# A change to a kernel

A Trainium2 kernel in raw Bass. Each change is traced through the code before it is run; then its result is given, and at the end why.

## The inputs

From the reference program:

~~~python
D_MODEL = 1024
BATCH = 1
SEQ = 512
DEPTH = 2
N_EVEN = (DEPTH + 1) // 2
N_ODD = DEPTH // 2
GDN_HEAD_DIM = 128
GDN_WIDTH = D_MODEL // 2
GDN_HEADS = GDN_WIDTH // GDN_HEAD_DIM
CONV_K = 4
CHUNK = 64
S5_WIDTH = D_MODEL - GDN_WIDTH
S5_GROUP = 16
S5_GROUPS = S5_WIDTH // S5_GROUP
S5_STATE = 64
SB_HEAD_DIM = 128
SB_HEADS = D_MODEL // SB_HEAD_DIM
QBLOCK = 128
FFN_HIDDEN = -(-8 * D_MODEL // (3 * 256)) * 256
EVEN_IN = 4 * GDN_WIDTH + 2 * GDN_HEADS + S5_WIDTH
NORM_EPS = 1e-6
kernel_name = "hybrid_gdn_s5_stickbreak_adaln"
~~~

The reference program's inputs, by name, type and shape:

~~~text
x: float32 [1, 512, 1024]
c: float32 [1, 1024]
ada_w: float32 [2, 1024, 6144]
ada_b: float32 [2, 6144]
norm_mix_w: float32 [2, 1024]
norm_ffn_w: float32 [2, 1024]
ffn_w_in: float32 [2, 1024, 5632]
ffn_w_out: float32 [2, 2816, 1024]
hy_w_in: float32 [1, 1024, 2568]
hy_conv_w: float32 [1, 4, 1536]
hy_a_log: float32 [1, 4]
hy_dt_bias: float32 [1, 4]
hy_head_norm_w: float32 [1, 128]
s5_lam_re: float32 [1, 32, 64]
s5_lam_im: float32 [1, 32, 64]
s5_log_dt: float32 [1, 32]
s5_b_re: float32 [1, 32, 64, 16]
s5_b_im: float32 [1, 32, 64, 16]
s5_c_re: float32 [1, 32, 16, 64]
s5_c_im: float32 [1, 32, 16, 64]
s5_d: float32 [1, 512]
s5_glu_w: float32 [1, 512, 512]
s5_glu_b: float32 [1, 512]
hy_w_out: float32 [1, 1024, 1024]
sb_w_in: float32 [1, 1024, 3072]
sb_w_out: float32 [1, 1024, 1024]
final_norm_w: float32 [1024]
~~~

## The kernel

This version passes the check below. Parts that the changes do not touch are left out, as marked.

~~~python
from contextlib import ExitStack
import numpy as np
import concourse.bass as bass
from concourse import mybir
F32 = mybir.dt.float32
F32R = mybir.dt.float32r
I32 = mybir.dt.int32
ALU = mybir.AluOpType
ACT = mybir.ActivationFunctionType
AX = mybir.AxisListType
P = 128
T = 512
D = 1024
KT = D // P
TT = T // P
F = 2816
# ... lines 17 to 20 left out
G, GH, GP = 32, 16, 64
PAIRS = G // 2
SC = 8
# ... lines 24 to 34 stand in the diff
              ("u", "w"), ("s0",), ("ws1",), ("s1",), ("ws2",), ("s2",), ("ws3",)]
GDN_AT = {}
for _stage in GDN_STAGES:
# ... lines 38 to 50 left out
def trunk(nc, x, c, ada_w, ada_b, norm_mix_w, norm_ffn_w, ffn_w_in, ffn_w_out, hy_w_in, hy_conv_w,
# ... lines 52 to 55 left out
    with ctx:
        base = -(-nc.sbuf_base // 64) * 64
        def at(name, offset, shape, dt=F32):
            return nc.alloc_sbuf_tensor_at(name, shape, dt, offset=base + round(offset * KB))
        h = at("h", 0, [P, KT, T])
        raw = [at(f"raw{s}", 16 + 8 * s, [P, 2048]) for s in range(2)]
        whi = [at(f"whi{s}", 32 + 8 * s, [P, 2048], F32R) for s in range(2)]
        wlo = [at(f"wlo{s}", 48 + 8 * s, [P, 2048], F32R) for s in range(2)]
        hn_hi = at("hn_hi", 64, [P, KT, T], F32R)
        hn_lo = at("hn_lo", 80, [P, KT, T], F32R)
# ... lines 66 to 71 stand in the diff
        norm_fold = at("norm_fold", 180.5, [P, KT + 1, 16])
        x_tok = at("x_tok", 64, [P, TT, D])
        x_sq = at("x_sq", 154, [P, TT, D])
        x_n = at("x_n", 120, [P, KT, T])
# ... lines 76 to 135 left out
        ones_r, tril_r = at("ones_r", 117, [P, P], F32R), at("tril_r", 117.5, [P, P], F32R)
        ident_r, below_r = at("ident_r", 118, [P, P], F32R), at("below_r", 118.5, [P, P], F32R)
        out_tok = at("out_tok", 64, [P, TT, D])
# ... lines 139 to 143 left out
        ident, ones, triu, tril, below = (small(n, [P, P])
                                          for n in ("ident", "ones", "triu", "tril", "below"))
        bd_lower = small("bd_lower", [P, P])
        level = [small(f"level{i}", [P, P]) for i in range(3)]
        tmp = [small(f"tmp{i}", [P, T]) for i in range(2)]
        S = at("S", 194.5, [P, NH, P])
        sq = small("sq", [P, T])
        skip = at("skip", 194.5, [GH, G, GH])
        sq_sum = small("sq_sum", [P, T])
# ... lines 153 to 155 left out
        vb = small("vb", [P, 93])
        ada_bias = small("ada_bias", [P, 96])
        mod = small("mod", [P, 96])
        c_col, c_act = small("c_col", [P, 8]), small("c_act", [P, 8])
        n_scale = small("n_scale", [P, KT])
        cst = small("cst", [P, 2])
        shift_bias = small("shift_bias", [P, 2])
# ... lines 163 to 184 left out
        root_row = diag[:, :, :].rearrange("p c i -> p (c i)")
# ... lines 186 to 191 left out
        CONV, NMIX, NFFN, NFIN, GLUB, HNW = 0, 48, 64, 80, 88, 92
        banks = ctx.enter_context(nc.psum_tensor("banks", [P, 8, T], F32))
        bank = [banks[:, i, :] for i in range(8)]
        flat = banks[:, :, :].rearrange("p b t -> p (b t)")
# ... lines 196 to 199 left out
        raw_in = [sem(f"raw{s}_loaded") for s in range(2)]
        hi_done, lo_done = sem("weights_hi_done"), sem("weights_lo_done")
        block_done, block_free = sem("block_done"), sem("block_free")
# ... lines 203 to 206 left out
        vec_t, vec_ready, c_ready = sem("vectors_turned"), sem("vectors_ready"), sem("c_ready_then_mod_folded")
        x_t, x_done = sem("x_turned"), sem("x_copied")
        xn_tok, xn_t, xn_done = sem("x_normed"), sem("x_normed_turned"), sem("x_normed_copied")
        ada0_ld = [sem(f"ada0_loaded{s}") for s in range(2)]
        first_ld = [sem(f"ada_first{g}_loaded") for g in range(8)]
        ba_rows, ba_copied = sem("ba_rows_summed"), sem("ba_rows_and_decay_rates")
        ada1_ld = [sem(f"ada1_loaded{s}") for s in range(2)]
        gate_ld = [sem(f"ada_gate{s}_loaded") for s in range(2)]
# ... lines 215 to 217 left out
        ada_used, mod_sum, mod_done = sem("ada_tiles_used"), sem("mod_summed"), sem("mod_ready")
# ... lines 219 to 222 left out
        pair_steps = sem("shift_products_and_first_pair")
        h_scaled, hi_norm, hn_done = sem("h_scaled"), sem("hn_hi_done"), sem("hn_done")
# ... lines 225 to 255 left out
        gate_act, up_mul, ff_hi_done = (sem(n) for n in (
            "gate_silu", "gate_times_up", "hidden_hi"))
# ... lines 258 to 262 left out
        sb_abs, cons_r = sem("sb_abs"), sem("rounded_constants")
# ... lines 264 to 266 left out
        fin_t, fin_copied, out_sem = sem("output_turned"), sem("output_copied"), sem("output_stored")
# ... lines 268 to 275 left out
        def pair_value(n, two):
            return 3 * n - 1 + two + n // 3
# ... lines 278 to 288 left out
        def carries():
            return tuple(q_pw[:, part, 0:7, :].rearrange("p s i -> p i s").unsqueeze(2)
                         .to_broadcast([P, PAIRS, 7, 7]) for part in range(2))
        def e_of(hd):
            return e_7 if hd == 7 else e_b
        def bc(ap, n):
# ... lines 295 to 300 stand in the diff
            def load_slot(n, s, views, first=False):
                if not first:
                    sp.wait_ge(lo_done, n - 1)
                for dst, src in views:
                    sp.dma_start(dst, src).then_inc(raw_in[s], 16)
            def cols(wt, col, k=KT, width=256):
                def views(s):
                    half = k // 2
                    dst = raw[s][:, 0:k * width].rearrange("p (k m) -> p k m", k=k)
                    src = wt[:, bass.ds(col, width)].rearrange("(k p) m -> p k m", p=P)
                    return [(dst[:, 0:half, :], src[:, 0:half, :]), (dst[:, half:k, :], src[:, half:k, :])]
                return views
# ... lines 313 to 426 left out
            with sp.Fori(0, 2) as i:
                for pair in range(2):
                    for kind in range(3):
                        s = (3 * pair + kind) % 2
                        load_slot(54 + 6 * i + 3 * pair + kind, s,
                                  cols(sb_w_in[0], kind * D + 256 * pair + 512 * i)(s))
            early, late = sb_w_out[0][0:6 * P, :], sb_w_out[0][6 * P:8 * P, :]
            with sp.Fori(0, 2) as i:
# ... lines 435 to 441 stand in the diff
                else:
                    sp.wait_ge(tok_act, 1)
                sp.dma_start(out[0].rearrange("(t p) d -> p t d", p=P)[:, t, :],
                             out_tok[:, t, :]).then_inc(out_sem, 16)
            sp.wait_ge(out_sem, 16 * TT)
        @block.tensor
        def _(pe):
            def pass3(o, lh, ll, rh, rl, first, last):
                pe.matmul(o, lh, rh, start=first, stop=False)
                pe.matmul(o, lh, rl, start=False, stop=False)
                return pe.matmul(o, ll, rh, start=False, stop=last)
            def gemm(b, s, j, rhs_hi, rhs_lo, k_tiles=KT, width=256, units=1, last_tile=None, between=None):
                mh = whi[s][:, 0:k_tiles * width].rearrange("p (k m) -> p k m", k=k_tiles)
                ml = wlo[s][:, 0:k_tiles * width].rearrange("p (k m) -> p k m", k=k_tiles)
# ... lines 456 to 464 left out
            def slot_ready(n):
                pe.wait_ge(lo_done, n + 1)
# ... lines 467 to 487 left out
            def halves(w_):
                return w_[:, :].rearrange("p (k two m) -> p k two m", k=KT, two=2)
# ... lines 490 to 879 left out
            def to_tokens(k):
                pe.wait_ge(h_scaled, 8 * 4 + k + 1)
                if k >= 2:
                    pe.wait_ge(fin_copied, k - 1)
                for t in range(TT):
                    last = pe.transpose(bank[4 + k % 2][:, t * P:(t + 1) * P],
                                        tmp[k % 2][:, t * P:(t + 1) * P], ident[:, :])
                last.then_inc(fin_t, 1)
# ... lines 888 to 890 left out
            def late_parts(b, half):
                def at_tile(k):
                    if k == 1:
                        folded_parts(b, 6 + 3 * half, 3, 3 + half)
                return at_tile
            def ffn(layer, slot, unit, n):
                for half, n_f in enumerate(HALVES):
                    def hidden_blocks(i, s, between=None, normed=0):
                        slot_ready(slot + 2 * i + s)
                        for two in range(2):
# ... lines 901 to 903 left out
                            else:
                                pe.wait_ge(block_free, unit + 4 * i + r - 3)
                            mh, ml = halves(whi[(slot + s) % 2]), halves(wlo[(slot + s) % 2])
                            for k in range(KT):
                                last = pass3(bank[r][:, :], mh[:, k, two, :], ml[:, k, two, :],
                                             hn_hi[:, k, :], hn_lo[:, k, :], k == 0, k == KT - 1)
                                if between is not None and two == 1 and k < KT - 1:
# ... lines 911 to 924 stand in the diff
                        with pe.Fori(0, n_f // 2) as i:
# ... lines 926 to 954 stand in the diff
                            gemm(s, (slot + s) % 2, 0, ff_hi, ff_lo, n_f, P, units=2,
                                 last_tile=unit if s == 0 else None)
                    slot, unit = slot + 8, unit + 16
            ffn(0, 16, B_FF0, 1)
            pe.wait_ge(cons_r, 1)
            def project(p_, m):
# ... lines 961 to 966 left out
                mh = whi[s][:, :].rearrange("p (k m) -> p k m", k=KT)
# ... lines 968 to 1089 left out
            values(7)
            first_heads(6)
            first_heads(7)
# ... lines 1093 to 1099 stand in the diff
        def _(act):
            count = [0]
            def step(ins):
                count[0] += 1
                ins.then_inc(act_step, 1)
                act.wait_ge(act_step, count[0])
# ... lines 1106 to 1109 left out
            def scaled(n, m):
                if m == 0:
                    act.wait_ge(factors, scale_value(n))
                act.activation(scaled_hi[n][:, m, :], h[:, m, :], ACT.Copy, scale=n_scale[:, m:m + 1])\
                   .then_inc(sc_hi_done, 1)
# ... lines 1115 to 1175 left out
            def hi(n, s, width=2048, first=False):
                act.wait_ge(raw_in[s], raw_value(n))
                if not first:
                    act.wait_ge(block_done, 2 * (n - 1))
                act.activation(whi[s][:, 0:width], raw[s][:, 0:width], ACT.Copy).then_inc(hi_done, 1)
            def hi_at(n0, i, per, s, width=2048):
                act.wait_ge(raw_in[s], 32 * (n0 // 2 + 1) + 16 * per * i)
                act.wait_ge(block_done, 2 * (n0 - 1) + 2 * per * i)
                act.activation(whi[s][:, 0:width], raw[s][:, 0:width], ACT.Copy).then_inc(hi_done, 1)
            def raw_value(n):
# ... lines 1186 to 1192 stand in the diff
                    norm_root(n)
                hi(slot + 1, (slot + 1) % 2)
                if n < 3:
# ... lines 1196 to 1206 left out
            def square(value, n, m, i=None):
                at_ = m if i is None else m + 4 * i
                act.wait_ge(block_free, value)
                act.wait_ge(sq_added, 8 * n + at_)
                act.activation(sq[:, :], h[:, at_, :], ACT.Square).then_inc(sq_done, 1)
# ... lines 1212 to 1379 left out
            def ffn(layer, slot, unit, n):
                act.preload_act_table(ACT.Silu)
                hidden = FT * layer
                for half, n_f in enumerate(HALVES):
                    def hidden_tiles(i, first=False):
                        for s in range(2):
# ... lines 1386 to 1396 left out
                            act.wait_ge(up_mul, m + 1)
                            act.activation(ff_hi[:, 2 * i + s, :], value[:, :], ACT.Copy)\
                               .then_inc(ff_hi_done, 1)
                    if half == 0:
                        hidden_tiles(0, True)
# ... lines 1402 to 1433 stand in the diff
            def projected(p_, m):
                kind, j, n = m // 2, m % 2, 2 * (p_ % 2)
                act.wait_ge(block_done, B_SB + 6 * p_ + m + 1)
# ... lines 1437 to 1521 left out
            for m in range(KT):
                if m < 4:
                    act.wait_ge(out_added, m + 1)
                else:
                    act.wait_ge(block_free, B_OUT1 + 6 + m - 3)
                act.wait_ge(sq_added, 8 * 3 + max(m - 1, 0) + 1)
                act.activation(sq_two[m % 2][:, :], h[:, m, :], ACT.Square).then_inc(sq_done, 1)
                if m > 1:
                    scaled(3, m - 2)
# ... lines 1531 to 1537 stand in the diff
        @block.vector
        def _(dve):
            count = [0]
            def step(ins):
                count[0] += 1
                ins.then_inc(dve_step, 1)
                dve.wait_ge(dve_step, count[0])
            TTO, TS, STT = dve.tensor_tensor, dve.tensor_scalar, dve.scalar_tensor_tensor
            MUL, ADD, SUB, MAX, MIN = ALU.mult, ALU.add, ALU.subtract, ALU.max, ALU.min
# ... lines 1547 to 1577 left out
            def fold(acc, part=0, parts=1):
                for n in range(parts):
                    last = dve.tensor_reduce(mod_fold[:, 32 * (part + n):32 * (part + n) + 32],
                                             acc[:, n * D:(n + 1) * D].rearrange("p (j a) -> p j a", a=32),
                                             AX.X, ADD, apply_transpose=True)
                return last
# ... lines 1584 to 1606 left out
            def mod_parts(n, part, parts=2):
                dve.wait_ge(mod_sum, n + 1)
                c_ = slice(8 * part, 8 * (part + parts))
                b = (0, 0, 7, 5, 4)[n]
                TTO(mod[:, c_], bank[b][:, c_], ada_bias[:, c_], ADD).then_inc(mod_done, 1)
# ... lines 1612 to 1619 left out
            def lo(n, s, width=2048):
                dve.wait_ge(hi_done, n + 1)
                TTO(wlo[s][:, 0:width], raw[s][:, 0:width], whi[s][:, 0:width].bitcast(F32), SUB)\
                    .then_inc(lo_done, 1)
            def norm_scale(n, scale_w, shift):
                dve.wait_ge(mod_done, (1, 2, 4, 5)[n])
                STT(n_scale[:, :], mod[:, shift + 8:shift + 16], 1.0, vb[:, scale_w:scale_w + 8],
                    ADD, MUL).then_inc(factors, 1)
            def scaled_lo_of(n, m):
                dve.wait_ge(sc_hi_done, 8 * (n - 1) + m + 1)
                STT(scaled_lo[n][:, m, :], h[:, m, :], n_scale[:, m:m + 1], scaled_hi[n][:, m, :].bitcast(F32),
                    MUL, SUB).then_inc(sc_done, 1)
# ... lines 1632 to 1645 left out
            def root_spread(n):
                dve.wait_ge(sd_done, root_value(n))
                step(dve.reciprocal(rstd[:, :], rstd[:, :]))
                for c_ in range(TT):
                    TS(diag[:, c_, :], ident[:, :], rstd[:, c_:c_ + 1], None, MUL).then_inc(factors, 1)
            def normed(n, k):
# ... lines 1652 to 1662 stand in the diff
            def late_norm(n, shift, slot, unit, banks_of, scale):
                root_spread(n)
                lo(slot + 1, (slot + 1) % 2)
# ... lines 1666 to 2010 left out
            def residual(value, b, gate, m, units=1):
                dve.wait_ge(block_done, value)
                STT(h[:, m, :], bank[b], mod[:, bass.ds(gate + m, 1)], h[:, m, :], MUL, ADD)\
                    .then_inc(block_free, units)
# ... lines 2015 to 2028 left out
            norm_scale(1, NFFN, 24)
            residual_blocks(B_OUT0, 12, 1, 16, (4, 5, 6, 7, 0, 1, 2, 3))
            late_norm(1, 24, 16, B_FF0, (0, 1), 1.0)
# ... lines 2032 to 2041 stand in the diff
                            value = tmp[1]
                            if first and s == 0:
                                value = sq_sum
                                dve.wait_ge(pair_steps, pair_value(n, 1))
                                dve.wait_ge(gate_act, m + 1)
# ... lines 2047 to 2059 left out
                            if with_gate:
                                for t in range(2 + 3 * s, 5 + 3 * s):
                                    ada0_tile(5, t)
                                if s == 1:
                                    dve.wait_ge(ada_used, 32)
                                    fold(gate_acc).then_inc(c_ready, 1)
                            if ada_i is not None:
                                dve.wait_ge(ada1_ld[s], 64 * half + 16 * ada_i)
                                dve.wait_ge(ada_used, 30 + 8 * half + s + 2 * ada_i)
                                STT(ada1_acc[:, :], ada1_in[s][:, :], c_act[:, bass.ds(ada_i * 2 + (s - 2), 1)],
# ... lines 2070 to 2126 stand in the diff
            late_norm(2, 48, 54, B_SB, PROJECT_BANKS, float(P) ** -0.5)
            dve.wait_ge(block_free, B_SB + 2)
            sums_cleared()
# ... lines 2130 to 2212 left out
            for m in range(KT):
# ... lines 2214 to 2222 left out
                if m == 0:
                    dve.wait_ge(pair_steps, RAW_71_READ)
                    lo(71, 1)
                if 4 <= m < 7:
                    scaled_lo_of(3, m - 4)
# ... lines 2228 to 2234 stand in the diff
            dve.wait_ge(fin_copied, KT)
            for t in range(3):
                TS(out_tok[:, t, :], out_tok[:, t, :], rstd[:, t:t + 1], None, MUL).then_inc(tok_dve, 1)
        @block.gpsimd
        def _(pool):
            count = [0]
            def step(ins):
                count[0] += 1
                ins.then_inc(pool_step, 1)
                pool.wait_ge(pool_step, count[0])
            MUL, ADD, SUB = ALU.mult, ALU.add, ALU.subtract
# ... lines 2246 to 2414 left out
~~~

## The check

Each version is built for the chip and then run in the instruction-level simulator with its race detector on. The run must end, and the outputs must be finite and agree with the reference within bounds. A version can fail by a data race, a semaphore race, a deadlock, NaN or inf, wrong values, a read of memory that it has not written, or a refusal by the build. The simulator fills memory that was never written with NaN and refuses most reads of bytes that still belong to an earlier tile. The race detector takes semaphore waits and drains, with what follows from them, as order. Queue order serves between TensorE's matmuls and transposes, except in the row-tile case below; on another engine it does not order a compute instruction's write after an earlier compute instruction's read, whatever the distance. It also counts as data races, when nothing orders them, two engines on one PSUM bank and 32-partition quadrant, reads included; two matmuls from different row tiles of one tiling mode into one bank and quadrant; and two Pool instructions in which different Q7 cores both read or both write the same 16 partitions, the cores being counted from each operand's start partition. A wait on an engine's compute instruction covers its earlier compute instructions. Most reads of SBUF or PSUM bytes last written under another tensor's name are refused, padding included.

## Change 1, to the kernel above

~~~diff
--- before.py
+++ after.py
@@ -24,11 +24,21 @@
 NC = T // SC
 HALVES = (12, 10)
 FT = sum(HALVES)
+PLAIN = 4
+T_AT = (0, 2, 1, 3)
+THIRDS = (8, 8, 6)
+IN_SLOT = (71, 87, 103)
+OUT_SLOT = tuple(a + b for a, b in zip(IN_SLOT, THIRDS))
+FIRST_Q = (0, 4, 12)
+LAST_Q = tuple(sum(THIRDS[:t + 1]) - PLAIN - 1 for t in range(3))
 B_U, B_QKV, B_Z, B_GLU, B_OUT0, B_FF0 = 0, 4, 16, 20, 24, 32
 FF_UNITS = 2 * (HALVES[0] + HALVES[1]) + 2 * 16
 B_SB = B_FF0 + FF_UNITS
 B_OUT1 = B_SB + 24
 B_FF1 = B_OUT1 + 10
+OUT_UNIT = tuple(B_FF1 + 2 * PLAIN + 16 * t for t in range(3))
+Q_SLOT = [IN_SLOT[t] + (PLAIN if t == 0 else 0) + q - FIRST_Q[t]
+          for t in range(3) for q in range(FIRST_Q[t], LAST_Q[t] + 1)]
 GDN_STAGES = [("gr",), ("kt", "vt"), ("lt",), ("at",), ("l",),
               ("d2", "d2t"), ("x1",), ("d4", "d4t"), ("x2",), ("d8t",), ("x3",), ("xt",),
               ("z0",), ("xc0",), ("xtc0",), ("z1",), ("xc1",), ("xtc1",), ("z2",), ("xtc2",),
@@ -66,6 +76,13 @@
         gs_hi, gs_lo = at("gs_hi", 116, [P, KT, T], F32R), at("gs_lo", 162, [P, KT, T], F32R)
         ff_hi = at("ff_hi", 96, [P, 12, T], F32R)
         ff_lo = at("ff_lo", 120, [P, 12, T], F32R)
+        ff1_hi, ff1_lo = at("ff1_hi", 96, [P, 8, T], F32R), at("ff1_lo", 112, [P, 8, T], F32R)
+        t_hi, t_lo = at("t_hi", 128, [P, 4, 4, 256], F32R), at("t_lo", 144, [P, 4, 4, 256], F32R)
+        t_full = at("t_full", 144, [P, 4, 4, 256])
+        sum_full = [at(f"sum_full{s}", o, [P, 3, 512]) for s, o in enumerate((166, 182))]
+        hn_full = at("hn_full", 160, [P, KT, T])
+        sum_hi = [at(f"sum_hi{s}", o, [P, 3, 512], F32R) for s, o in enumerate((160, 172))]
+        sum_lo = [at(f"sum_lo{s}", o, [P, 3, 512], F32R) for s, o in enumerate((166, 182))]
         ada1_in = [at(f"ada1_in{s}", 144 + 12 * s, [P, 3072]) for s in range(2)]
         ada1_acc = at("ada1_acc", 168, [P, 3072])
         qk_fold = at("qk_fold", 177.625, [P, 64])
@@ -295,6 +312,28 @@
             return ap.unsqueeze(2).to_broadcast([P, ap.shape[1], n])
         def perm(ap):
             return ap.rearrange("p (c j) -> p j c", j=SC)
+        gate_sum, hidden_new = first_ld[0], first_ld[1]
+        w_sums, sum_hi_done, sum_lo_done, seven, copied = first_ld[3:8]
+        t_shifted, t_summed, t_hi_done, t_done = gate_ld[0], gate_ld[1], ada0_ld[0], ada0_ld[1]
+        def after_first(n):
+            return 48 + n
+        def after_two(n):
+            return 16 + n
+        def after_ada(n):
+            return 144 + n
+        def quarters(w_):
+            return w_[:, :].rearrange("p (q k m) -> p q k m", q=4, k=4)
+        def slot_left(eng, n):
+            if n in Q_SLOT:
+                eng.wait_ge(seven, after_two(7 * Q_SLOT.index(n) + 7))
+            elif n < IN_SLOT[0] + PLAIN:
+                eng.wait_ge(block_done, B_FF1 + 2 * (n - IN_SLOT[0] + 1))
+            else:
+                t = max(t for t in range(3) if OUT_SLOT[t] <= n)
+                eng.wait_ge(block_done, OUT_UNIT[t] + 2 * (n - OUT_SLOT[t] + 1))
+        gate_bank = [flat[:, T * n + 256:T * n + 768] for n in (5, 1)]
+        up_bank = (bank[4], bank[0])
+        first_terms, last_terms = sq, root_row
         block = ctx.enter_context(nc.Block())
         @block.sync
         def _(sp):
@@ -435,7 +474,26 @@
                 for s in range(2):
                     load_slot(66 + 2 * i + s, s, cols(early, 512 * i + 256 * s, k=6)(s))
             load_slot(70, 0, cols(late, 0, k=2, width=1024)(0))
-            ffn(1, 71)
+            def hidden_slot(n, tile):
+                b = n % 2
+                sp.wait_ge(lo_done, n - 1)
+                if n in Q_SLOT:
+                    dst = raw[b][:, :].rearrange("p (two k m) -> p k two m", k=KT, two=2)
+                else:
+                    dst = raw[b][:, :].rearrange("p (k two m) -> p k two m", k=KT, two=2)
+                for two in range(2):
+                    src = ffn_w_in[1][:, bass.ds(two * F + tile * P, P)]
+                    sp.dma_start(dst[:, :, two, :], src.rearrange("(k p) m -> p k m", p=P))\
+                      .then_inc(raw_in[b], 16)
+            tile = 0
+            for t, n_in in enumerate(THIRDS):
+                for j in range(n_in):
+                    hidden_slot(IN_SLOT[t] + j, tile + j)
+                rows = ffn_w_out[1][tile * P:(tile + n_in) * P, :]
+                for m in range(KT):
+                    n = OUT_SLOT[t] + m
+                    load_slot(n, n % 2, cols(rows, P * m, k=n_in, width=P)(n % 2))
+                tile += n_in
             for t in range(TT):
                 if t < 3:
                     sp.wait_ge(tok_dve, t + 1)
@@ -911,14 +969,13 @@
                                     between(k)
                             last.then_inc(block_done, 1)
                     if half == 0:
-                        first_pair(slot, unit, n, (0, 1), sums_at=2, rows_at=3 + layer)
+                        first_pair(slot, unit, n, (0, 1), sums_at=2, rows_at=3)
                         as_tiles_come(slot + 1, unit + 2, n, (2, 3), halves)
                         hidden_blocks(1, 0, normed=pair_value(n, 1))
                         hidden_blocks(1, 1)
-                        if layer == 0:
-                            hidden_blocks(2, 0)
-                            hidden_blocks(2, 1, gate_part)
-                        with pe.Fori(3 - layer, n_f // 2) as i:
+                        hidden_blocks(2, 0)
+                        hidden_blocks(2, 1, gate_part)
+                        with pe.Fori(3, n_f // 2) as i:
                             for s in range(2):
                                 hidden_blocks(i, s)
                     else:
@@ -926,29 +983,16 @@
                             for s in range(2):
                                 hidden_blocks(i, s)
                     slot, unit = slot + n_f, unit + 2 * n_f
-                    if layer == 1 and half == 1:
-                        for m in range(KT):
-                            s = m % 4
-                            slot_ready(slot + m)
-                            pe.wait_ge(block_free, unit + 2 * m - 3)
-                            gemm(s, (slot + m) % 2, 0, ff_hi, ff_lo, n_f, P, units=2,
-                                 last_tile=unit if m == 0 else None)
-                            if m > 0:
-                                to_tokens(m - 1)
-                        return
-                    first = 0
-                    if layer == 0:
-                        for m in range(3):
-                            slot_ready(slot + m)
-                            pe.wait_ge(block_free, unit + 2 * m - 3)
-                            gemm(m, (slot + m) % 2, 0, ff_hi, ff_lo, n_f, P, units=2,
-                                 last_tile=unit if m == 0 else None,
-                                 between=late_parts(5 - half, half) if m == 2 else None)
-                        slot_ready(slot + 3)
-                        pe.wait_ge(block_free, unit + 3)
-                        gemm(3, (slot + 3) % 2, 0, ff_hi, ff_lo, n_f, P, units=2)
-                        first = 1
-                    with pe.Fori(first, 2) as i:
+                    for m in range(3):
+                        slot_ready(slot + m)
+                        pe.wait_ge(block_free, unit + 2 * m - 3)
+                        gemm(m, (slot + m) % 2, 0, ff_hi, ff_lo, n_f, P, units=2,
+                             last_tile=unit if m == 0 else None,
+                             between=late_parts(5 - half, half) if m == 2 else None)
+                    slot_ready(slot + 3)
+                    pe.wait_ge(block_free, unit + 3)
+                    gemm(3, (slot + 3) % 2, 0, ff_hi, ff_lo, n_f, P, units=2)
+                    with pe.Fori(1, 2) as i:
                         for s in range(4):
                             slot_ready(slot + 4 * i + s)
                             pe.wait_ge(block_free, unit + 8 * i + 2 * s - 3)
@@ -1093,7 +1137,80 @@
             pe.wait_ge(sbo_done, 8)
             for m in range(KT):
                 last_heads(m)
-            ffn(1, 71, B_FF1, 3)
+            def plain_slot(j):
+                n, unit = IN_SLOT[0] + j, B_FF1 + 2 * j
+                slot_ready(n)
+                mh, ml = halves(whi[n % 2]), halves(wlo[n % 2])
+                for two in range(2):
+                    if j == 2:
+                        pe.wait_ge(pair_steps, pair_value(3, 1))
+                    else:
+                        pe.wait_ge(block_free, unit + two - 3)
+                    for k in range(KT):
+                        last = pass3(bank[2 * (j % 2) + two][:, :], mh[:, k, two, :], ml[:, k, two, :],
+                                     hn_hi[:, k, :], hn_lo[:, k, :], k == 0, k == KT - 1)
+                    last.then_inc(block_done, 1)
+            def half_product(o, wh, wl, rh, rl, first):
+                for k in range(4):
+                    pe.matmul(o, wh[:, k, :], rh[:, k, :], start=first and k == 0, stop=False, skip_group_check=True)
+                    pe.matmul(o, wh[:, k, :], rl[:, k, :], start=False, stop=False, skip_group_check=True)
+                    last = pe.matmul(o, wl[:, k, :], rh[:, k, :], start=False, stop=k == 3, skip_group_check=True)
+                last.then_inc(seven, 1)
+            def strassen_slot(n0, q0, i, j):
+                def t_ready(c_):
+                    if q0 == 0:
+                        pe.wait_ge(t_done, after_ada(T_AT.index(c_) + 1))
+                b, q = (n0 + j) % 2, i * 2 + (q0 + j)
+                corner = (up_bank[b][:, 0:256], gate_bank[b][:, 0:256], gate_bank[b][:, 256:512])
+                mh, ml = quarters(whi[b]), quarters(wlo[b])
+                sh, sl = (x_[:, :, :].rearrange("p c (k m) -> p c k m", k=4) for x_ in (sum_hi[b], sum_lo[b]))
+                early, late = slice(0, 256), slice(256, 512)
+                pe.wait_ge(lo_done, i * 2 + (n0 + j + 1))
+                pe.wait_ge(up_mul, q + (FT + PLAIN - 1))
+                half_product(corner[0], mh[:, 0], ml[:, 0], hn_hi[:, 0:4, early], hn_lo[:, 0:4, early], True)
+                t_ready(0)
+                if q0 == 0 and j == 0:
+                    pe.wait_ge(gate_act, FT + PLAIN)
+                half_product(corner[2], mh[:, 2], ml[:, 2], t_hi[:, 0], t_lo[:, 0], True)
+                pe.wait_ge(sum_lo_done, q + after_two(1))
+                pe.wait_ge(copied, q * 4 + after_two(1))
+                t_ready(1)
+                half_product(corner[0], sh[:, 1], sl[:, 1], t_hi[:, 1], t_lo[:, 1], False)
+                half_product(corner[1], mh[:, 1], ml[:, 1], hn_hi[:, 4:8, early], hn_lo[:, 4:8, early], True)
+                pe.wait_ge(copied, q * 4 + after_two(3))
+                t_ready(2)
+                half_product(corner[0], sh[:, 0], sl[:, 0], t_hi[:, 2], t_lo[:, 2], False)
+                pe.wait_ge(copied, q * 4 + after_two(2))
+                half_product(corner[2], sh[:, 2], sl[:, 2], hn_hi[:, 4:8, late], hn_lo[:, 4:8, late], False)
+                pe.wait_ge(copied, q * 4 + after_two(4))
+                t_ready(3)
+                half_product(corner[0], mh[:, 3], ml[:, 3], t_hi[:, 3], t_lo[:, 3], False)
+            def out_block(t, m):
+                n, n_in = OUT_SLOT[t] + m, THIRDS[t]
+                mh, ml = (x_[n % 2][:, 0:n_in * P].rearrange("p (k m) -> p k m", k=n_in) for x_ in (whi, wlo))
+                slot_ready(n)
+                pe.wait_ge(block_free, max(B_FF1, OUT_UNIT[t] + 2 * m - 6))
+                if m == 0:
+                    pe.wait_ge(block_free, OUT_UNIT[t])
+                    pe.wait_ge(hidden_new, after_first(LAST_Q[t]))
+                for k in range(n_in):
+                    if m == 0 and k == n_in - 1:
+                        pe.wait_ge(hidden_new, after_first(LAST_Q[t] + 1))
+                    last = pass3(bank[m % 4][:, :], mh[:, k, :], ml[:, k, :], ff1_hi[:, k, :], ff1_lo[:, k, :],
+                                 k == 0, k == n_in - 1)
+                last.then_inc(block_done, 2)
+            first_pair(71, B_FF1, 3, (0, 1), sums_at=2, rows_at=4)
+            as_tiles_come(72, B_FF1 + 2, 3, (2, 3), halves)
+            plain_slot(2)
+            plain_slot(3)
+            for t in range(3):
+                with pe.Fori(0, (LAST_Q[t] + 1 - FIRST_Q[t]) // 2) as i:
+                    for j in range(2):
+                        strassen_slot(Q_SLOT[FIRST_Q[t]], FIRST_Q[t], i, j)
+                for m in range(KT):
+                    out_block(t, m)
+                    if t == 2 and m > 0:
+                        to_tokens(m - 1)
             to_tokens(KT - 1)
             mean_square(4)
         @block.scalar
@@ -1186,7 +1303,7 @@
                 return 32 * (n // 2 + 1)
             def norm_hi(n, shift, k):
                 act.wait_ge(h_scaled, 8 * n + k + 1)
-                act.activation(hn_hi[:, k, :], tmp[k % 2][:, :], ACT.Identity,
+                act.activation(hn_hi[:, k, :], hn_full[:, k, :] if n == 3 else tmp[k % 2][:, :], ACT.Identity,
                                bias=mod[:, shift + k:shift + k + 1]).then_inc(hi_norm, 1)
             def late_norm(n, shift, slot, unit):
                 if n == 3:
@@ -1402,32 +1519,24 @@
                     with act.Fori(1 - half, n_f // 2) as i:
                         hidden_tiles(i)
                     slot, unit, hidden = slot + n_f, unit + 2 * n_f, hidden + n_f
-                    final = layer == 1 and half == 1
                     if half == 0:
                         with act.Fori(0, 2) as i:
                             for s in range(4):
                                 hi_at(slot + 2 + s, i, 4, (slot + s) % 2, n_f * P if s < 2 else 2048)
                     else:
                         act.preload_act_table(ACT.Sqrt)
-                        if layer == 0:
-                            act.wait_ge(block_done, unit)
-                            act.activation(ones_r[:, :], ones[:, :], ACT.Copy)
-                            act.activation(ident_r[:, :], ident[:, :], ACT.Copy)
-                            act.activation(below_r[:, :], below[:, :], ACT.Copy)
-                            act.activation(tril_r[:, :], tril[:, :], ACT.Copy).then_inc(cons_r, 1)
+                        act.wait_ge(block_done, unit)
+                        act.activation(ones_r[:, :], ones[:, :], ACT.Copy)
+                        act.activation(ident_r[:, :], ident[:, :], ACT.Copy)
+                        act.activation(below_r[:, :], below[:, :], ACT.Copy)
+                        act.activation(tril_r[:, :], tril[:, :], ACT.Copy).then_inc(cons_r, 1)
                         for m in range(KT):
-                            if m == 6 and not final:
+                            if m == 6:
                                 hi(slot + 2 + m, (slot + m) % 2)
                             square(unit + 2 * m + 2, n + 1, m)
-                            if not final:
-                                scaled(n + 1, m)
+                            scaled(n + 1, m)
                             if m < 6:
                                 hi(slot + 2 + m, (slot + m) % 2, n_f * P)
-                            if final:
-                                act.wait_ge(fin_t, m + 1)
-                                act.activation(out_tok[:, :, m * P:(m + 1) * P],
-                                               bank[4 + m % 2].rearrange("p (t f) -> p t f", t=TT), ACT.Copy)\
-                                   .then_inc(fin_copied, 1)
                     slot, unit = slot + 8, unit + 16
             ffn(0, 16, B_FF0, 1)
             late_norm(2, 48, 54, B_SB)
@@ -1531,7 +1640,106 @@
             scaled(3, 6)
             scaled(3, 7)
             late_norm(3, 72, 71, B_FF1)
-            ffn(1, 71, B_FF1, 3)
+            def split(n, part):
+                b = n % 2
+                if part == 0:
+                    act.wait_ge(raw_in[b], raw_value(n))
+                    slot_left(act, n - 2)
+                    act.activation(whi[b][:, 0:1024], raw[b][:, 0:1024], ACT.Copy)
+                    return
+                act.wait_ge(w_sums, after_two(4 * Q_SLOT.index(n) + 2))
+                act.activation(whi[b][:, 1024:2048], raw[b][:, 1024:2048], ACT.Copy).then_inc(hi_done, 1)
+            def split_sums(q):
+                b = Q_SLOT[q] % 2
+                act.wait_ge(w_sums, after_two(4 * q + 4))
+                act.activation(sum_hi[b][:, :, :], sum_full[b][:, :, :], ACT.Copy).then_inc(sum_hi_done, 1)
+            def split_out(n, n_in):
+                act.wait_ge(raw_in[n % 2], raw_value(n))
+                slot_left(act, n - 2)
+                act.activation(whi[n % 2][:, 0:n_in * P], raw[n % 2][:, 0:n_in * P], ACT.Copy).then_inc(hi_done, 1)
+            def term(q, dst, src, after):
+                act.wait_ge(seven, after_two(7 * q + after))
+                act.activation(dst, src, ACT.Copy).then_inc(copied, 1)
+            def gate_of(q):
+                act.wait_ge(gate_sum, after_first(2 * q + 1))
+                act.activation(tmp[0][:, :], tmp[0][:, :], ACT.Silu).then_inc(gate_act, 1)
+            def hidden_hi(tile, at_, src):
+                act.wait_ge(up_mul, FT + tile + 1)
+                act.activation(ff1_hi[:, at_, :], src[:, :], ACT.Copy).then_inc(ff_hi_done, 1)
+            def shifted(k):
+                act.wait_ge(hn_done, 8 * 3 + k + 1)
+                act.activation(hn_full[:, k, :], hn_full[:, k, :], ACT.Identity, bias=mod[:, 72 + k:73 + k])\
+                   .then_inc(t_shifted, 1)
+            def plain_gate(j):
+                act.wait_ge(block_done, B_FF1 + 2 * j + 1)
+                act.activation(tmp[0][:, :], bank[2 * (j % 2)], ACT.Silu).then_inc(gate_act, 1)
+            def t_rounded(c_):
+                act.wait_ge(t_summed, after_two(c_ + 1))
+                act.activation(t_hi[:, T_AT[c_]], t_full[:, T_AT[c_]], ACT.Copy).then_inc(t_hi_done, 1)
+            act.preload_act_table(ACT.Silu)
+            act.wait_ge(pair_steps, pair_value(3, 0))
+            act.activation(sq[:, :], sq[:, :], ACT.Silu, bias=shift_bias[:, 0:1]).then_inc(gate_act, 1)
+            for k in range(3):
+                shifted(k)
+            hidden_hi(0, 0, sq_sum)
+            plain_gate(1)
+            hi(74, 0)
+            hidden_hi(1, 1, tmp[1])
+            for k in range(3, KT):
+                shifted(k)
+            plain_gate(2)
+            for c_ in range(4):
+                t_rounded(c_)
+            split(75, 0)
+            split(75, 1)
+            hidden_hi(2, 2, tmp[1])
+            split_sums(0)
+            plain_gate(3)
+            for t in range(3):
+                n_in = THIRDS[t]
+                for q in range(FIRST_Q[t], LAST_Q[t] + 1):
+                    n, b = Q_SLOT[q], Q_SLOT[q] % 2
+                    before, last = q > FIRST_Q[t], q == LAST_Q[t]
+                    x_, y_ = gate_bank[b], up_bank[b]
+                    if before:
+                        gate_of(q - 1)
+                    if last:
+                        split_out(n + 1, n_in)
+                    else:
+                        split(n + 1, 0)
+                    term(q, first_terms[:, 0:256], y_[:, 0:256], 1)
+                    if not last:
+                        split(n + 1, 1)
+                    if q > 0:
+                        act.wait_ge(gate_sum, after_first(2 * q))
+                    term(q, last_terms[:, 256:512], x_[:, 256:512], 2)
+                    term(q, first_terms[:, 256:512], y_[:, 0:256], 3)
+                    if not last:
+                        split_sums(q + 1)
+                    if before or t == 0:
+                        hidden_hi(q + PLAIN - 1, q - FIRST_Q[t] - 1 + (PLAIN if t == 0 else 0), tmp[1])
+                    term(q, last_terms[:, 0:256], y_[:, 0:256], 5)
+                q, n = LAST_Q[t], OUT_SLOT[t]
+                gate_of(q)
+                hidden_hi(q + PLAIN, n_in - 1, tmp[1])
+                split_out(n + 1, n_in)
+                if t == 2:
+                    act.preload_act_table(ACT.Sqrt)
+                for m in range(KT):
+                    if t == 2:
+                        square(OUT_UNIT[2] + 2 * m + 2, 4, m)
+                    if m < 6:
+                        split_out(n + 2 + m, n_in)
+                    if t < 2 and m == 5:
+                        split_sums(q + 1)
+                    if t < 2 and m == 6:
+                        split(n + KT, 0)
+                        split(n + KT, 1)
+                    if t == 2:
+                        act.wait_ge(fin_t, m + 1)
+                        act.activation(out_tok[:, :, m * P:(m + 1) * P],
+                                       bank[4 + m % 2].rearrange("p (t f) -> p t f", t=TT), ACT.Copy)\
+                           .then_inc(fin_copied, 1)
             norm_root(4)
             act.wait_ge(fin_rstd, 1)
             act.activation(out_tok[:, 3, :], out_tok[:, 3, :], ACT.Copy, scale=rstd[:, 3:4]).then_inc(tok_act, 1)
@@ -1652,11 +1860,12 @@
                 dve.wait_ge(factors, scale_value(n))
                 if k >= 2:
                     dve.wait_ge(hn_done, 8 * n + k - 1)
-                STT(tmp[k % 2][:, :], h[:, k, :], n_scale[:, k:k + 1], root_row, MUL, MUL)\
+                STT(hn_full[:, k, :] if n == 3 else tmp[k % 2][:, :], h[:, k, :], n_scale[:, k:k + 1], root_row,
+                    MUL, MUL)\
                     .then_inc(h_scaled, 1)
             def normed_lo(n, shift, k):
                 dve.wait_ge(hi_norm, 8 * n + k + 1)
-                STT(hn_lo[:, k, :], tmp[k % 2][:, :], mod[:, shift + k:shift + k + 1],
+                STT(hn_lo[:, k, :], hn_full[:, k, :] if n == 3 else tmp[k % 2][:, :], mod[:, shift + k:shift + k + 1],
                     hn_hi[:, k, :].bitcast(F32), ADD, SUB).then_inc(hn_done, 1)
             def sums_cleared():
                 dve.memset(sq_sum[:, :], 0.0).then_inc(sq_added, 1)
@@ -2032,10 +2241,9 @@
             def ffn(layer, slot, unit, n, gate):
                 hidden = FT * layer
                 for half, n_f in enumerate(HALVES):
-                    if layer == 0:
-                        if half == 1:
-                            mod_parts(3, 6, 3)
-                            step(dve.memset(ada1_acc[:, :], 0.0))
+                    if half == 1:
+                        mod_parts(3, 6, 3)
+                        step(dve.memset(ada1_acc[:, :], 0.0))
                     def hidden_tiles(i, ada_i=None, with_gate=False, first=False):
                         for s in range(2):
                             m = hidden + 2 * i + s
@@ -2070,57 +2278,44 @@
                                     ada1_acc[:, :], MUL, ADD).then_inc(ada_used, 1)
                     if half == 0:
                         hidden_tiles(0, first=True)
-                    if layer == 0 and half == 0:
+                    if half == 0:
                         step(dve.memset(ada1_acc[:, :], 0.0))
                         hidden_tiles(1, with_gate=True)
                         with dve.Fori(1, 5) as i:
                             hidden_tiles(i + 1, ada_i=i)
-                    elif layer == 0:
+                    else:
                         with dve.Fori(1, 5) as i:
                             hidden_tiles(i - 1, ada_i=i)
                         hidden_tiles(4)
-                    else:
-                        with dve.Fori(1 - half, n_f // 2) as i:
-                            hidden_tiles(i)
                     slot, unit, hidden = slot + n_f, unit + 2 * n_f, hidden + n_f
-                    if layer == 0 and half == 0:
+                    if half == 0:
                         mod_parts(2, 5, 1)
                         dve.wait_ge(mod_done, 3)
-                    final = layer == 1 and half == 1
                     if half == 0:
-                        if layer == 0:
-                            for s in range(4):
-                                residual(unit + 2 * s + 2, s, gate, s, units=2)
-                                lo(slot + 2 + s, (slot + s) % 2, n_f * P if s < 2 else 2048)
-                                if s == 0:
-                                    dve.wait_ge(ada_used, 40)
-                                    fold(ada1_acc, parts=3).then_inc(c_ready, 1)
-                        with dve.Fori(1 - layer, 2) as i:
+                        for s in range(4):
+                            residual(unit + 2 * s + 2, s, gate, s, units=2)
+                            lo(slot + 2 + s, (slot + s) % 2, n_f * P if s < 2 else 2048)
+                            if s == 0:
+                                dve.wait_ge(ada_used, 40)
+                                fold(ada1_acc, parts=3).then_inc(c_ready, 1)
+                        with dve.Fori(1, 2) as i:
                             for s in range(4):
                                 residual(unit + 8 * i + 2 * s + 2, s, gate, 4 * i + s, units=2)
                                 lo(slot + 2 + s + 4 * i, (slot + s) % 2, n_f * P if s < 2 else 2048)
                     else:
-                        if not final:
-                            norm_scale(n + 1, NMIX + 8, 48)
+                        norm_scale(n + 1, NMIX + 8, 48)
                         for m in range(KT):
                             residual(unit + 2 * m + 2, m % 4, gate, m, units=2)
-                            if final:
-                                if m >= 2:
-                                    dve.wait_ge(fin_t, m - 1)
-                                dve.wait_ge(block_free, unit + 2 * m + 2)
-                                TS(tmp[m % 2][:, :], h[:, m, :], vb[:, NFIN + m:NFIN + m + 1], None, MUL)\
-                                    .then_inc(h_scaled, 1)
-                            if m == 6 and not final:
+                            if m == 6:
                                 lo(slot + 2 + m, (slot + m) % 2)
                             fold_square(n + 1, m)
-                            if not final:
-                                scaled_lo_of(n + 1, m)
+                            scaled_lo_of(n + 1, m)
                             if m < 6:
                                 lo(slot + 2 + m, (slot + m) % 2, n_f * P)
-                            if m == 0 and not final:
+                            if m == 0:
                                 dve.wait_ge(ada_used, 48)
                                 fold(ada1_acc, parts=3).then_inc(c_ready, 1)
-                            if m == 5 and not final:
+                            if m == 5:
                                 shift_products(n + 1, 48, slot + 8)
                     slot, unit = slot + 8, unit + 16
             ffn(0, 16, B_FF0, 1, 40)
@@ -2228,7 +2423,138 @@
             for m in range(3, KT):
                 scaled_lo_of(3, m)
             late_norm(3, 72, 71, B_FF1, (0, 1), 1.0)
-            ffn(1, 71, B_FF1, 3, 88)
+            def plain_hidden(j):
+                dve.wait_ge(block_done, B_FF1 + 2 * j + 2)
+                dve.wait_ge(gate_act, FT + j + 1)
+                dve.wait_ge(block_free, B_FF1 + 2 * j)
+                TTO(tmp[1][:, :], tmp[0][:, :], bank[2 * (j % 2) + 1], MUL).then_inc(up_mul, 1)
+            def hidden_lo(tile, at_, src):
+                dve.wait_ge(ff_hi_done, FT + tile + 1)
+                last = TTO(ff1_lo[:, at_, :], src[:, :], ff1_hi[:, at_, :].bitcast(F32), SUB)
+                if tile < PLAIN:
+                    last.then_inc(block_free, 2)
+                else:
+                    last.then_inc(hidden_new, 1)
+            def t_low(n):
+                c_ = T_AT[n]
+                dve.wait_ge(t_hi_done, after_ada(n + 1))
+                dve.wait_ge(t_summed, after_two(4))
+                TTO(t_lo[:, c_], t_full[:, c_], t_hi[:, c_].bitcast(F32), SUB).then_inc(t_done, 1)
+            def sums_of(q):
+                b = Q_SLOT[q] % 2
+                a11, a12, a21, a22 = (raw[b][:, 512 * n:512 * n + 512] for n in range(4))
+                s3, s2, s4 = (sum_full[b][:, n, :] for n in range(3))
+                def first():
+                    dve.wait_ge(raw_in[b], 32 * (Q_SLOT[q] // 2 + 1))
+                    if q >= 2:
+                        dve.wait_ge(seven, after_two(7 * (q - 2) + 6))
+                    TTO(s3, a11, a21, ADD).then_inc(w_sums, 1)
+                def second():
+                    dve.wait_ge(w_sums, after_two(4 * q + 1))
+                    TTO(a21, a21, a22, ADD).then_inc(w_sums, 1)
+                    TTO(s2, s3, a22, ADD).then_inc(w_sums, 1)
+                def third():
+                    dve.wait_ge(w_sums, after_two(4 * q + 3))
+                    TTO(s4, s2, a12, ADD).then_inc(w_sums, 1)
+                return first, second, third
+            def low_sums(q):
+                b = Q_SLOT[q] % 2
+                dve.wait_ge(sum_hi_done, after_two(q + 1))
+                TTO(sum_lo[b][:, :, :], sum_full[b][:, :, :], sum_hi[b][:, :, :].bitcast(F32), SUB)\
+                    .then_inc(sum_lo_done, 1)
+            def gate_terms(q):
+                dve.wait_ge(seven, after_two(7 * q + 6))
+                dve.wait_ge(copied, after_two(4 * q + 3))
+                TTO(tmp[0][:, :], gate_bank[Q_SLOT[q] % 2], first_terms[:, :], ADD).then_inc(gate_sum, 1)
+            def up_terms(q):
+                dve.wait_ge(seven, after_two(7 * q + 7))
+                dve.wait_ge(copied, after_two(4 * q + 4))
+                TTO(up_bank[Q_SLOT[q] % 2][:, 256:512], last_terms[:, 0:256], last_terms[:, 256:512], ADD)\
+                    .then_inc(gate_sum, 1)
+            def gated(q):
+                dve.wait_ge(gate_act, FT + PLAIN + q + 1)
+                dve.wait_ge(gate_sum, after_first(2 * q + 2))
+                if q > 0:
+                    dve.wait_ge(hidden_new, after_first(q))
+                else:
+                    dve.wait_ge(block_free, OUT_UNIT[0])
+                STT(tmp[1][:, :], up_bank[Q_SLOT[q] % 2], -1.0, tmp[0][:, :], MUL, MUL).then_inc(up_mul, 1)
+            dve.wait_ge(pair_steps, pair_value(3, 1))
+            dve.wait_ge(gate_act, FT + 1)
+            STT(sq_sum[:, :], sq_sum[:, :], shift_bias[:, 1:2], sq[:, :], ADD, MUL).then_inc(up_mul, 1)
+            hidden_lo(0, 0, sq_sum)
+            plain_hidden(1)
+            lo(74, 0)
+            hidden_lo(1, 1, tmp[1])
+            dve.wait_ge(t_shifted, after_two(4))
+            TTO(t_full[:, 0], hn_full[:, 0:4, 0:256], hn_full[:, 0:4, 256:512], SUB).then_inc(t_summed, 1)
+            dve.wait_ge(t_shifted, after_two(KT))
+            TTO(t_full[:, 2], hn_full[:, 4:8, 256:512], hn_full[:, 0:4, 256:512], SUB).then_inc(t_summed, 1)
+            dve.wait_ge(t_summed, after_two(1))
+            STT(t_full[:, 1], t_full[:, 0], -1.0, hn_full[:, 4:8, 256:512], MUL, SUB).then_inc(t_summed, 1)
+            dve.wait_ge(t_summed, after_two(3))
+            STT(t_full[:, 3], t_full[:, 1], -1.0, hn_full[:, 4:8, 0:256], MUL, SUB).then_inc(t_summed, 1)
+            t_low(0)
+            t_low(1)
+            for part in sums_of(0):
+                part()
+            plain_hidden(2)
+            lo(75, 1)
+            low_sums(0)
+            t_low(2)
+            t_low(3)
+            hidden_lo(2, 2, tmp[1])
+            for t in range(3):
+                n_in = THIRDS[t]
+                for q in range(FIRST_Q[t], LAST_Q[t] + 1):
+                    n, before, last = Q_SLOT[q], q > FIRST_Q[t], q == LAST_Q[t]
+                    if not last:
+                        first, second, third = sums_of(q + 1)
+                        first()
+                    if before:
+                        gate_terms(q - 1)
+                    elif t > 0:
+                        residual(OUT_UNIT[t - 1] + 16, 3, 88, KT - 1, units=2)
+                    else:
+                        plain_hidden(3)
+                    if not last:
+                        second()
+                    if before:
+                        up_terms(q - 1)
+                    if not last:
+                        third()
+                    if before:
+                        gated(q - 1)
+                    lo(n + 1, (n + 1) % 2, n_in * P if last else 2048)
+                    if before:
+                        hidden_lo(q + PLAIN - 1, q - FIRST_Q[t] - 1 + (PLAIN if t == 0 else 0), tmp[1])
+                    elif t == 0:
+                        hidden_lo(3, 3, tmp[1])
+                    if not last:
+                        low_sums(q + 1)
+                q, n = LAST_Q[t], OUT_SLOT[t]
+                gate_terms(q)
+                up_terms(q)
+                gated(q)
+                hidden_lo(q + PLAIN, n_in - 1, tmp[1])
+                lo(n + 1, (n + 1) % 2, n_in * P)
+                for m in range(KT if t == 2 else KT - 1):
+                    residual(OUT_UNIT[t] + 2 * m + 2, m % 4, 88, m, units=2)
+                    if t == 2:
+                        if m >= 2:
+                            dve.wait_ge(fin_t, m - 1)
+                        dve.wait_ge(block_free, OUT_UNIT[2] + 2 * m + 2)
+                        TS(tmp[m % 2][:, :], h[:, m, :], vb[:, NFIN + m:NFIN + m + 1], None, MUL)\
+                            .then_inc(h_scaled, 1)
+                        fold_square(4, m)
+                    if m < 6:
+                        lo(n + 2 + m, (n + m) % 2, n_in * P)
+                    if t < 2 and m == 5:
+                        for part in sums_of(q + 1):
+                            part()
+                        low_sums(q + 1)
+                    if t < 2 and m == 6:
+                        lo(n + KT, n % 2)
             dve.wait_ge(sd_done, 8)
             dve.reciprocal(rstd[:, :], rstd[:, :]).then_inc(fin_rstd, 1)
             dve.wait_ge(fin_rstd, 1)
~~~

### Trace

1. Hunks in order.
- Constants: PLAIN, THIRDS (8,8,6), IN_SLOT, OUT_SLOT, Q_SLOT, OUT_UNIT.
- SBUF names: ff1_hi/lo, t_hi/lo/full, hn_full, sum_hi/lo/full.
- Helpers: reused semaphores with bases 48, 16 and 144, slot_left, gate_bank, up_bank, first_terms = sq, last_terms = root_row.
- SP: hidden_slot and three output groups.
- PE: ffn restricted to layer 0; plain_slot, strassen_slot, out_block.
- ACT: norm_hi reads hn_full; split, term, gate_of, t_rounded.
- DVE: normed into hn_full; layer-0 ffn; sums_of, low_sums, gate_terms, up_terms, gated.

2. Slot numbers. OUT_SLOT = 79, 95, 109; FIRST_Q = 0, 4, 12; LAST_Q = 3, 11, 17. Q_SLOT is 75..78, 87..94, 103..108, so even q always has b=1. B_FF1 = 32+76+24+10 = 142 = 2*71. The PE loops make 2, 4 and 3 trips of two, covering 4, 8 and 6 slots. They agree.

3. Does the algebra hold? Q slots store g1, g2, u1, u2. The sums are s3=g1+u1, u1:=u1+u2, s2=g1+u1+u2, s4=s2+g2. The t blocks are t0=b11-b12, t2=b22-b12, t1=-t0-b22, t3=-t1-b21. With A21=-u1 and A22=-u2 this is Winograd's form: products P1, P5, P6, P2, P7, P3, -P4 in issue order. first_terms holds P1 | P1+P6, and gate_bank holds P2 | P5+P3, so their sum is the gate. up_bank early is P1+P6+P7-P4; late is (P1+P6+P7)+P5. Both are minus up, and `gated` multiplies by -1.0. Correct.

4. Accumulation bits. b=1 uses bank 0, the upper half of bank 1 and the lower half of bank 2; b=0 uses 4, 5, 6. Each corner has its own bank, so no start clears another corner. The Trainium skill's PSUM page says such a clear covers a 2 KiB bank and the quadrants written. Reopened sums use start=False, their bits still set, and that page permits a synchronised read mid-group.

5. Bank conflicts inside a slot. Half 3 waits copied 4q+1 (P1 read); half 5 waits 4q+3; half 6 has passed 4q+3, above its 4q+2; half 7 waits 4q+4. gate_terms reads banks 5/6 or 1/2 after product 6, while half 7 is in bank 4 or 0. up_terms waits seven 7q+7 and copied 4q+4. Closed.

6. Bank reuse. PE waits up_mul q+25. gated(q) brings it to 27+q, so q-2 is finished. q=0 waits 25, meaning plain tile 2 has left banks 0 and 1; bank 2 waits gate_act 26, plain_gate(3). q=4 waits 29, gated(2), which does not name residuals m=4..6 in banks 0..2. Can PE overwrite them? PE also waits lo_done 88, and `lo(n + KT, n % 2)` for slot 87 is issued after residual m=6; the wait covers earlier DVE work. Bank 3 is not used. Closed.

7. Output blocks. Plain tiles add 8 to block_free, giving OUT_UNIT[0]; each third adds 16. m=0 waits hidden_new for LAST_Q, so the tile before last is finished and banks 0..2 are free; the last k waits one more. m=4 waits OUT_UNIT+2, residual 0. For t=1 the seventh residual runs at q=4, before t=1's blocks need OUT_UNIT[1].

8. Weights. hidden_slot issues two DMAs, 32 per slot, as `32 * (n // 2 + 1)` expects. Reload of raw waits lo of n-2; sums are earlier DVE work. a21 is overwritten after w_sums 4q+1, and ACT reads it after 4q+2. whi waits slot_left(n-2): slot 76 waits block_done 150, slot 77 waits seven for q=0, slot 81 waits out block 0. wlo follows through hi_done. Slot 73's hi and lo fall in left-out lines; both engines start at 74 alike.

9. Sum buffers. sum_full[b] waits seven 7(q-2)+6, past the last sum operand read. sum_lo lies on sum_full and is written after sum_hi_done; PE reads the sum_lo name. sum_hi0 at 160 and sum_full0 at 166 lie on hn_full: DVE passes t_summed 4 in t_low and ACT passes it in t_rounded. sum_hi1 at 172..178 is after that too. Earlier occupants of 182..188 are left out.

10. t buffers. Chunks are summed 0, 2, 1, 3, matching T_AT; t_lo overwrites t_full only after t_summed 4 and the matching t_hi_done. PE's t_ready(1) waits 147, the third. In-place shifted waits hn_done, which covers norm_hi's read as well as normed_lo's.

11. DVE write after read on tmp. gate_terms(q) overwrites tmp[0] read by gated(q-1): hidden_lo between them waits ff_hi_done, which ACT raises after up_mul. For q=0, hidden_lo(3) serves plain_hidden(3). gated overwrites tmp[1] after hidden_new q, or block_free OUT_UNIT[0]. In the final loop tmp[1] is covered by hidden_new, then block_done. ACT's first_terms write follows gate_of(q-1); last_terms waits gate_sum 2q, the count after up_terms(q-1).

12. Deadlock, start. DVE does t_low(0), t_low(1), sums(0), plain_hidden(2), lo(75), low_sums(0); ACT has done four t_rounded, then split(75), hidden_hi(2), split_sums(0), plain_gate(3). Each waits only on earlier items. Middle q: ACT term 1 needs lo(n) from the previous trip; split(n+1,1) needs DVE second(), reached after gate_terms(q-1). DVE lo(n+1) needs that split, and low_sums needs split_sums after product 3, whose operands are ready. Transition: sums_of(4) at m=5 needs lo(85), from m=4; split(87,0) needs block m=6.

13. Last third. fin_t m+1 needs out_block m+1, whose lo ran in trip m-1; DVE waits fin_t m-1. Bank 4's last reader, gated(17), precedes h_scaled 33. No cycle.

14. Legality: operands are SBUF or one PSUM input per DVE instruction; each 256-column matmul stays in one bank. The starting counts 48, 16, 144 rest on left-out loads and cannot be checked.

15. No fault was followed to a failure. The riskiest new access is slot 87's matmul into banks 0..2 after the residuals, closed by the lo_done 88 wait. What remains uncertain is the hidden semaphore bases and the earlier owners of 160..188. The forecast is a pass.

Verdict before the run: it passes the check (chance of passing: 77 in 100).

### Result

The version passed the check. It also gave the right result on a Trainium2 chip.

## Why change 1 passed

A near version failed with a data race:

~~~text
PsumBankConflict: PSUM bank conflict (core 0): Activation READ(banks) and the earlier PE WRITE(banks) both use PSUM bank 6, partitions 0-31, and nothing orders them: the earlier instruction is PE instruction #4838 and engine Activation is only synchronized with PE instructions through #4814.
Prior Instruction I-5844 :  PE Matmult out=[dt.float32@banks_set+3072:[[4096, 128], [1, 256]]] in=[dt.float32r@hn_hi_56_set+3584:[[4096, 128], [1, 256]], dt.float32r@wlo1_55_set+896:[[2048, 128], [1, 128]]] start_tensor_calc=False stop_tensor_calc=True tile_size=(128, 128) tile_position=(0, 0)  update:S[ada_first6_loaded]++1
[cut]
~~~

From that version to this one:

~~~diff
--- before.py
+++ after.py
@@ -332,5 +332,6 @@
                 t = max(t for t in range(3) if OUT_SLOT[t] <= n)
                 eng.wait_ge(block_done, OUT_UNIT[t] + 2 * (n - OUT_SLOT[t] + 1))
-        gate_bank, up_bank = (bank[4], bank[6]), (bank[5], bank[7])
+        gate_bank = [flat[:, T * n + 256:T * n + 768] for n in (5, 1)]
+        up_bank = (bank[4], bank[0])
         first_terms, last_terms = sq, root_row
         block = ctx.enter_context(nc.Block())
@@ -1169,4 +1170,6 @@
                 half_product(corner[0], mh[:, 0], ml[:, 0], hn_hi[:, 0:4, early], hn_lo[:, 0:4, early], True)
                 t_ready(0)
+                if q0 == 0 and j == 0:
+                    pe.wait_ge(gate_act, FT + PLAIN)
                 half_product(corner[2], mh[:, 2], ml[:, 2], t_hi[:, 0], t_lo[:, 0], True)
                 pe.wait_ge(sum_lo_done, q + after_two(1))
@@ -1174,8 +1177,9 @@
                 t_ready(1)
                 half_product(corner[0], sh[:, 1], sl[:, 1], t_hi[:, 1], t_lo[:, 1], False)
-                half_product(corner[1], mh[:, 1], ml[:, 1], hn_hi[:, 4:8, early], hn_lo[:, 4:8, early], False)
+                half_product(corner[1], mh[:, 1], ml[:, 1], hn_hi[:, 4:8, early], hn_lo[:, 4:8, early], True)
                 pe.wait_ge(copied, q * 4 + after_two(3))
                 t_ready(2)
                 half_product(corner[0], sh[:, 0], sl[:, 0], t_hi[:, 2], t_lo[:, 2], False)
+                pe.wait_ge(copied, q * 4 + after_two(2))
                 half_product(corner[2], sh[:, 2], sl[:, 2], hn_hi[:, 4:8, late], hn_lo[:, 4:8, late], False)
                 pe.wait_ge(copied, q * 4 + after_two(4))
@@ -1710,7 +1714,7 @@
                         act.wait_ge(gate_sum, after_first(2 * q))
                     term(q, last_terms[:, 256:512], x_[:, 256:512], 2)
+                    term(q, first_terms[:, 256:512], y_[:, 0:256], 3)
                     if not last:
                         split_sums(q + 1)
-                    term(q, first_terms[:, 256:512], y_[:, 0:256], 3)
                     if before or t == 0:
                         hidden_hi(q + PLAIN - 1, q - FIRST_Q[t] - 1 + (PLAIN if t == 0 else 0), tmp[1])
~~~

The easiest place to break is ACT reading a partial product while PE fills another corner. `term(q, last_terms[:, 256:512], x_[:, 256:512], 2)` waits only for product 2, and product 4 into corner 1 does not wait for that copy.

In the near version b = 1 put corners 1 and 2 both in `bank[6]`. The named write has offset 3072 = 6*512, width 256, moving offset 3584 (k = 7) and `wlo1` offset 896 (quarter 1, k = 3). It is product 4's last matmul, updating `seven`. The ACT read is likely term 2; the message prints no ACT instruction.

Now `flat[:, T * n + 256:T * n + 768]` puts corner 1 in bank 1 or 5 and corner 2 in bank 2 or 6. Product 4 starts its own bank with True, and product 6, which returns to corner 2, first waits `pe.wait_ge(copied, q * 4 + after_two(2))`. The new use of bank 2 at q = 0 waits gate_act 26, after `plain_gate(3)` has read it.

The deciding rule, from the Trainium skill's PSUM page and the message, is that two engines on one bank and quadrant need order, even at disjoint columns.

The trace in hindsight. The forecast was right, and steps 4 and 5 decided it: "Each corner has its own bank", then the copied counts. Step 5 never names the closest pair, term 2 against product 4; step 4's layout closes it. Step 7 is false in "the seventh residual runs at q=4": the one run there has m = KT - 1 = 7, the eighth. Its conclusion stands. The other recounted numbers hold, among them block_done 150, t_done 147, up_mul 29 and lo_done 88. Steps 8, 9, 14 and 15 left open slot 73's splits, the earlier owners of 160 to 188 and the bases 48, 16 and 144. The simulator pass settles these for the checker, and the chip gave the right result.

To carry over. When a kernel copies a partial PSUM result out while TensorE works on other parts of the same product, check each copy against every matmul that may run beside it by bank and quadrant, not by column. Where the copied bank is written again, find the wait on that copy.
